# A change to a kernel

A Trainium2 kernel in Tile for eight cores. Each change is traced through the code before it is run; then its result is given, and at the end why.

## The inputs

From the reference program:

~~~python
D_MODEL = 2048
BATCH = 1
SEQ = 256
DEPTH = 1
CHUNK = 64
HEAD_DIM = 64
D_MIX = D_MODEL
A_WIDTH = D_MIX // 4
B_WIDTH = D_MIX // 4
C_WIDTH = D_MIX // 4
D_WIDTH = D_MIX - A_WIDTH - B_WIDTH - C_WIDTH
A_HEADS = A_WIDTH // HEAD_DIM
B_HEADS = B_WIDTH // HEAD_DIM
C_HEADS = C_WIDTH // (2 * HEAD_DIM)
A_DECAY_LORA = 64
A_ICLR_LORA = 64
A_GATE_LORA = 128
B_LEFT_CHUNKS = 8
B_BAND = (B_LEFT_CHUNKS + 1) * CHUNK
REL_CLIP = 128
T5_BUCKETS = 32
T5_MAX_DIST = 128
Q_BLOCK = 128
CONV_WIDTH = 3
N_GROUPS = 4
EXPERTS_PER_GROUP = 8
N_EXPERTS = N_GROUPS * EXPERTS_PER_GROUP
TOP_K_IN_GROUP = 2
EXPERT_HIDDEN = 256
RMS_EPS = 1e-6
RWKV_GN_EPS = 64e-5
SUBLN_EPS = 1e-5
NEG_INF = -1e30
A_COLS = 3 * A_WIDTH + A_DECAY_LORA + A_ICLR_LORA + A_GATE_LORA
B_COLS = 3 * B_WIDTH
C_COLS = 3 * C_WIDTH
D_COLS = 3 * D_WIDTH
IN_COLS = A_COLS + B_COLS + C_COLS + D_COLS
kernel_name = "hybrid_parallel_heads_streaming_encoder"
~~~

The reference program's inputs, by name, type and shape, before any split over the cores:

~~~text
x: bfloat16 [1, 256, 2048]
w_in: bfloat16 [1, 2048, 6400]
w_out: bfloat16 [1, 2048, 2048]
norm_mix: bfloat16 [1, 2048]
norm_ffn: bfloat16 [1, 2048]
norm_final: bfloat16 [2048]
rwkv_mu: bfloat16 [1, 1792]
rwkv_w0: bfloat16 [1, 512]
rwkv_w2: bfloat16 [1, 64, 512]
rwkv_a0: bfloat16 [1, 512]
rwkv_a2: bfloat16 [1, 64, 512]
rwkv_g2: bfloat16 [1, 128, 512]
rwkv_k_k: bfloat16 [1, 512]
rwkv_k_a: bfloat16 [1, 512]
rwkv_r_k: bfloat16 [1, 8, 64]
rwkv_gn_w: bfloat16 [1, 512]
rwkv_gn_b: bfloat16 [1, 512]
band_rel_bias: bfloat16 [1, 8, 257]
t5_rel_bias: bfloat16 [32, 4]
diff_lambda_q1: bfloat16 [1, 64]
diff_lambda_k1: bfloat16 [1, 64]
diff_lambda_q2: bfloat16 [1, 64]
diff_lambda_k2: bfloat16 [1, 64]
diff_subln_w: bfloat16 [1, 128]
conv_w: bfloat16 [1, 3, 512]
router_group_w: bfloat16 [1, 2048, 4]
router_group_b: bfloat16 [1, 4]
router_expert_w: bfloat16 [1, 2048, 32]
router_expert_b: bfloat16 [1, 32]
expert_w_gate: bfloat16 [1, 32, 2048, 256]
expert_w_up: bfloat16 [1, 32, 2048, 256]
expert_w_down: bfloat16 [1, 32, 256, 2048]
~~~

## The kernel

This version passes the check below.

~~~python
import math
import numpy as np
from concourse import bass, mybir
BF = mybir.dt.bfloat16
F32 = mybir.dt.float32
ALU = mybir.AluOpType
ACT = mybir.ActivationFunctionType
AX = mybir.AxisListType
C = ("core_a", "core_b", "hbm")
DBG = {}
GROUP = [list(range(8))]
def input_shard_spec():
    return {
        "w_out": (None, None, C),
        "norm_ffn": (None, C),
        "rwkv_w0": (None, C),
        "rwkv_a0": (None, C),
        "rwkv_k_k": (None, C),
        "rwkv_k_a": (None, C),
        "rwkv_r_k": (None, C, None),
        "rwkv_gn_w": (None, C),
        "rwkv_gn_b": (None, C),
        "rwkv_w2": (None, None, C),
        "rwkv_a2": (None, None, C),
        "rwkv_g2": (None, None, C),
        "conv_w": (None, None, C),
        "router_group_w": (None, C, None),
        "router_expert_w": (None, C, None),
        "expert_w_gate": (None, C, None, None),
        "expert_w_up": (None, C, None, None),
        "expert_w_down": (None, C, None, None),
    }
def _t5_bucket(rel):
    ret = 16 if rel > 0 else 0
    n = abs(rel)
    if n < 8:
        return ret + n
    large = 8 + int(np.float32(np.log(np.float32(n) / np.float32(8))) / np.float32(math.log(16.0)) * np.float32(8))
    return ret + min(large, 15)
def _consts():
    i = np.arange(128)
    s, t = i[:, None], i[None, :]
    same = lambda b: (s // b) == (t // b)
    cols = []
    cols.append(np.eye(128))
    cols.append((s + t == 127) * 1.0)
    cols.append((same(64) & (s < t)) * 1.0)
    cols.append((same(64) & (s <= t)) * 1.0)
    cols.append((same(16) & (s < t)) * 1.0)
    cols.append((same(32) & ~same(16) & (s < t)) * 1.0)
    cols.append((same(64) & ~same(32) & (s < t)) * 1.0)
    cols.append((same(16) & (s > t)) * 1.0)
    cols.append((s < t) * 1.0)
    cols.append((s // 8 == t // 8) * 1.0)
    rep = np.zeros((128, 128)); rep[:8] = (np.arange(8)[:, None] == (t % 8))
    cols.append(rep)
    neg = np.zeros((128, 64)); neg[:64] = -1e30
    cols.append(neg)
    oh = np.zeros((384, 384))
    for m in range(383):
        d = 255 - m
        oh[min(max(d, -128), 128) + 128, m] = 1.0
        oh[257 + _t5_bucket(-d), m] = 1.0
    oh = oh.reshape(3, 128, 384).transpose(1, 0, 2).reshape(128, 1152)
    cols.append(oh)
    return np.concatenate(cols, 1)
def _core_consts():
    col = np.zeros((8, 128, 4)); row = np.zeros((8, 3, 128))
    for c in range(8):
        b = 1.0 if c < 4 else 0.0
        col[c, :, 0] = b; col[c, :, 1] = 1 - b
        col[c, 0, 2] = b; col[c, 1:33, 2] = 1 - b
        row[c, 0, :64] = 1.0; row[c, 0, 64:] = 1 - b
        row[c, 1, 64:] = b
        row[c, 2, :] = 1 - b
    return col.astype(np.float32), row.astype(np.float32).reshape(8, 384)
def kernel(tc, ins, outs):
    nc = tc.nc
    import ml_dtypes
    V, S, G, T = nc.vector, nc.scalar, nc.gpsimd, nc.tensor
    out = outs[0]
    pid = nc.partition_id()
    p4 = pid % 4
    cst_d = nc.inline_tensor(_consts().astype(ml_dtypes.bfloat16), name="cst")
    ccol_np, crow_np = _core_consts()
    ccol_d = nc.inline_tensor(ccol_np, name="ccol")
    crow_d = nc.inline_tensor(crow_np, name="crow")
    idt_d = nc.inline_tensor(np.eye(128).astype(ml_dtypes.bfloat16), name="idt")
    rv_d = nc.dram_tensor("rv_scratch", [2, 384], BF)
    def dbg(ap, name, shape, dt):
        if name in DBG:
            d = nc.dram_tensor(name, shape, dt)
            nc.sync.dma_start(out=d[:], in_=ap)
    def mm(o, l, r, start=True, stop=True):
        return T.matmul(o, lhsT=l, rhs=r, start=start, stop=stop, skip_group_check=True)
    def tt(o, a, b, op, e=V):
        return e.tensor_tensor(out=o, in0=a, in1=b, op=op)
    def ts(o, a, s1, s2, op0, op1=None, e=V):
        if op1 is None:
            return e.tensor_scalar(out=o, in0=a, scalar1=s1, scalar2=None, op0=op0)
        return e.tensor_scalar(out=o, in0=a, scalar1=s1, scalar2=s2, op0=op0, op1=op1)
    def stt(o, a, s, b, op0, op1, e=V):
        return e.scalar_tensor_tensor(out=o, in0=a, scalar=s, in1=b, op0=op0, op1=op1)
    MUL, ADD, SUB, MAX, POW = ALU.mult, ALU.add, ALU.subtract, ALU.max, ALU.pow
    with tc.sbuf_pool(name="sb", bufs=1) as sb, tc.sbuf_pool(name="wk", bufs=2) as wk, tc.psum_pool(name="ps", bufs=4) as ps, tc.psum_pool(name="pa", bufs=2) as pa:
        cnt = [0]
        def tile(shape, dt, name=None, pool=sb, **kw):
            cnt[0] += 1
            return pool.tile(shape, dt, name=name or f"t{cnt[0]}", **kw)
        def acc(tag="acc"):
            cnt[0] += 1
            return pa.tile([128, 512], F32, name=f"pa{cnt[0]}", tag=tag)
        def att():
            return acc("att")
        alt = [0]
        def acc4():
            alt[0] += 1
            return acc("acc" if alt[0] % 2 else "att")
        def sm(dt=F32):
            cnt[0] += 1
            return ps.tile([128, 512 if dt == F32 else 1024], dt, name=f"pm{cnt[0]}", tag="sm")
        mhalf = tile([128, 2], F32, "mhalf")
        V.memset(mhalf[:], -0.5)
        epsc = tile([128, 4], F32, "epsc")
        V.memset(epsc[:, 0:1], 64e-5)
        V.memset(epsc[:, 1:2], 1e-5)
        V.memset(epsc[:, 2:3], 0.5 * math.log(1e10))
        def rsq(a):
            tt(a, a, mhalf[:, 0:a.shape[1]], POW, e=G)
        x = tile([128, 2, 2048], BF, "x", tag="A")
        xr = ins["x"][0].rearrange("(a p) d -> p a d", p=128)
        prev = []
        def after(i_, dep):
            tc.add_manual_dep(i_.ins, dep.ins.name, mybir.DependencyInfo(mybir.DependencyClass.Sync, mybir.DependencyReason.DATA), reason="order")
            return i_
        def D(out, in_, lim=3, gate=None):
            i_ = nc.sync.dma_start(out=out, in_=in_)
            if gate is not None:
                after(i_, gate)
            if len(prev) >= lim:
                tc.add_manual_dep(i_.ins, prev[-lim].ins.name, mybir.DependencyInfo(mybir.DependencyClass.Sync, mybir.DependencyReason.DATA), reason="bounded prefetch")
            prev.append(i_)
        L = nc.sync.dma_start
        NR = 18
        rows = tile([32, 128], BF, "rows")
        G.memset(rows[:], 0.0)
        mu = ins["rwkv_mu"]
        lw = tile([128, 2, 64], BF, "lw")
        rb = tile([2, 384], BF, "rb")
        G.memset(rb[:], 0.0)
        lamr = tile([1, 4, 64], BF, "lamr")
        ccol = tile([128, 4], F32, "ccol")
        crow = tile([128, 3, 128], F32, "crow")
        wr = tile([128, 2, 36], BF, "wr")
        rbias = tile([128, 36], BF, "rbias")
        gm8 = tile([8, 256], BF, "gm8")
        G.dma_start(out=lw[0:64, 0], in_=ins["rwkv_w2"][0])
        G.dma_start(out=lw[64:128, 0], in_=ins["rwkv_a2"][0])
        G.dma_start(out=lw[:, 1], in_=ins["rwkv_g2"][0])
        G.dma_start(out=rb[0:2, 0:257], in_=ins["band_rel_bias"][0, bass.ds(p4 * 2, 2), :])
        for i in range(2):
            G.dma_start(out=rb[i:i + 1, 257:289], in_=ins["t5_rel_bias"][:, bass.ds(p4, 1)].rearrange("b h -> h b"), allow_slow_non_contiguous=True)
        for i, n in enumerate(("diff_lambda_q1", "diff_lambda_q2", "diff_lambda_k1", "diff_lambda_k2")):
            G.dma_start(out=lamr[:, i], in_=ins[n][:, :])
        G.dma_start(out=ccol[:], in_=ccol_d[bass.ds(pid, 1)].rearrange("o p f -> (o p) f"))
        G.dma_start(out=crow[:].rearrange("p a b -> p (a b)"), in_=crow_d[bass.ds(pid, 1), :].to_broadcast([128, 384]))
        idt = tile([128, 128], BF, "idt")
        nc.sync.dma_start(out=idt[:], in_=idt_d[:])
        ident = idt[:]
        gmr = tile([16, 128], BF, "gmr")
        S.dma_start(out=gmr[:], in_=ins["norm_mix"][0].rearrange("(k p) -> k p", p=128))
        for h in range(2):
            for a in range(2):
                D(x[:, a, 1024 * h:1024 * h + 1024], xr[:, a, 1024 * h:1024 * h + 1024])
        W = ins["w_in"][0].rearrange("(k p) c -> p k c", p=128)
        wT12 = tile([128, 2, 16, 128], BF, "wT12", tag="EF")
        wT1, wT2 = wT12[:, 0], wT12[:, 1]
        wT34 = tile([128, 16, 256], BF, "wT34", tag="D")
        wQK = tile([128, 2, 16, 128], BF, "wQK", tag="GH")
        wQ, wK = wQK[:, 0], wQK[:, 1]
        wV7 = tile([128, 2, 16, 128], BF, "wV7", tag="VT")
        wV, wT7 = wV7[:, 0], wV7[:, 1]
        cst = tile([128, 2624], BF, "cst")
        flip = cst[:, 128:256]
        D(wT1[:, :, 64:128], W[:, :, bass.ds(pid * 64 + 512, 64)])
        L(out=rows[0:1, 0:64], in_=mu[:, bass.ds(pid * 64, 64)])
        L(out=rows[0:1, 64:128], in_=mu[:, bass.ds(pid * 64 + 512, 64)])
        L(out=rows[1:2, 0:64], in_=mu[:, bass.ds(pid * 64 + 1024, 64)])
        L(out=rows[2:4, :], in_=mu[0, 1536:1792].rearrange("(a p) -> a p", p=128))
        D(wT1[:, :, 0:64], W[:, :, bass.ds(pid * 64, 64)])
        L(out=rows[4:5, 0:64], in_=ins["rwkv_w0"][:, :])
        L(out=rows[4:5, 64:128], in_=ins["rwkv_a0"][:, :])
        L(out=rows[6:7, 0:64], in_=ins["rwkv_k_k"][:, :])
        L(out=rows[7:8, 0:64], in_=ins["rwkv_k_a"][:, :])
        D(wT34[:], W[:, :, 1536:1792])
        L(out=rows[8:9, 0:64], in_=ins["rwkv_r_k"][0])
        L(out=rows[9:10, 0:64], in_=ins["rwkv_gn_w"][:, :])
        L(out=rows[10:11, 0:64], in_=ins["rwkv_gn_b"][:, :])
        L(out=rows[11:14, 64:128], in_=ins["conv_w"][0])
        L(out=rows[14:15, :], in_=ins["diff_subln_w"][:, :])
        L(out=rows[15:17, :], in_=ins["norm_ffn"][0].rearrange("(a p) -> a p", p=128))
        D(cst[:], cst_d[:])
        D(wT2[:, :, 0:64], W[:, :, bass.ds(pid * 64 + 1024, 64)])
        D(wT2[:, :, 64:128], W[:, :, bass.ds(pid * 64 + 4864, 64)])
        bco = pid * 128 + (pid // 4) * 1024 + 1792
        D(wQ, W[:, :, bass.ds(bco, 128)])
        D(wK, W[:, :, bass.ds(bco + 512, 128)])
        D(wV, W[:, :, bass.ds(bco + 1024, 128)])
        D(wT7[:, :, 0:64], W[:, :, bass.ds(pid * 64 + 5376, 64)])
        D(wT7[:, :, 64:128], W[:, :, bass.ds(pid * 64 + 5888, 64)])
        L(out=wr[:, :, 0:4], in_=ins["router_group_w"][0].rearrange("(a p) e -> p a e", p=128))
        L(out=wr[:, :, 4:36], in_=ins["router_expert_w"][0].rearrange("(a p) e -> p a e", p=128))
        L(out=rbias[:, 0:4], in_=ins["router_group_b"][:, :].to_broadcast([128, 4]))
        L(out=rbias[:, 4:36], in_=ins["router_expert_b"][:, :].to_broadcast([128, 32]))
        L(out=gm8[:], in_=ins["norm_final"][:].rearrange("(b c) -> b c", b=8))
        xs = tile([128, 2, 256], BF, "xs")
        D(xs[:], xr[:, :, bass.ds(pid * 256, 256)])
        ones = tile([128, 128], F32, "ones")
        G.memset(ones[:], 1.0)
        onesb = tile([128, 128], BF, "onesb")
        G.memset(onesb[:], 1.0)
        identf = tile([128, 128], F32, "identf")
        G.tensor_copy(identf[:], ident)
        iot = tile([128, 128], F32, "iot")
        G.iota(iot[:], [[1, 128]], base=0, channel_multiplier=0, allow_small_or_imprecise_dtypes=True)
        cent = tile([64, 64], F32, "cent")
        ts(cent[:], ident[0:64, 0:64], 1.0 / 64, None, SUB, e=G)
        pt = sm(BF)
        T.transpose(pt[:, 0:16], gmr[:], ident[0:16, 0:16])
        gmix = tile([128, 16], F32, "gmix")
        ts(gmix[:], pt[:, 0:16], 1.0, None, SUB)
        xhi = tile([128, 16, 256], BF, "xhi", tag="B")
        xlo = tile([128, 16, 256], BF, "xlo", tag="Cc")
        for kk in range(0, 16, 2):
            cnt[0] += 1
            pt = (ps if kk % 4 else pa).tile([128, 1024], BF, name=f"px{cnt[0]}", tag="sm" if kk % 4 else ("acc", "att")[kk // 4 % 2])
            for j in range(2):
                for a in range(2):
                    T.transpose(pt[:, j * 256 + a * 128:j * 256 + a * 128 + 128], x[:, a, (kk + j) * 128:(kk + j + 1) * 128], ident)
            S.copy(xhi[:, kk:kk + 2].rearrange("p a b -> p (a b)"), pt[:, 0:512])
            for k in (kk, kk + 1):
                ts(xlo[:, k], pt[:, (k - kk) * 256:(k - kk) * 256 + 256], gmix[:, k:k + 1], None, MUL)
        xsq = tile([128, 2, 2048], BF, "xsq", tag="Y")
        scr = tile([128, 8, 256], F32, "scr", tag="SCR")
        ssx4 = tile([128, 2, 2], F32, "ssx4")
        for h in range(2):
            for a in range(2):
                S.activation(xsq[:, a, 1024 * h:1024 * h + 1024], x[:, a, 1024 * h:1024 * h + 1024], ACT.Square, accum_out=ssx4[:, a, h:h + 1])
        ssx = tile([128, 2], F32, "ssx")
        tt(ssx[:], ssx4[:, :, 0], ssx4[:, :, 1], ADD)
        rsx = tile([128, 2], F32, "rsx")
        def diag_bcast(r, P, get=None, gate=None):
            dg = tile([128, 2, 128], F32, "dg", tag="t", pool=wk)
            for a in range(2):
                ts(dg[:, a], identf[:], r[:, a:a + 1], None, MUL)
            q = (get or sm)()
            m = mm(q[0:P, 0:256], ones[:, 0:P], dg[:].rearrange("p a b -> p (a b)"))
            if gate is not None:
                after(m, gate)
            return q[0:P, 0:256]
        def rstd_bcast(sq, P, sc, eps, op=ADD, get=None, gate=None, gate2=None):
            q = (get or sm)()
            for a in range(2):
                m = mm(q[:, a:a + 1], sq[:, a * 128:a * 128 + 128], ones[0:P, 0:1])
                if gate is not None:
                    after(m, gate)
            r = tile([128, 2], F32)
            ts(r[:], q[:, 0:2], sc, eps, MUL, op)
            rsq(r[:])
            return diag_bcast(r, P, get, gate2)
        ts(rsx[:], ssx[:], 1.0 / 2048, 1e-6, MUL, ADD)
        rsq(rsx[:])
        lastmm = [None]
        def proj(wt, c0, lo=True, get=acc):
            p = get()
            for k in range(16):
                last = mm(p[:, 0:256], wt[:, k, c0:c0 + 128], xhi[:, k], k == 0, not lo and k == 15)
            if lo:
                for k in range(16):
                    last = mm(p[:, 0:256], wt[:, k, c0:c0 + 128], xlo[:, k], False, k == 15)
            lastmm[0] = last
            return p
        def shift_mix(p, name):
            t = tile([128, 257], F32, name) if name == "t2" else tile([128, 257], F32, name, pool=wk, tag="t")
            G.memset(t[:, 0:1], 0.0)
            tt(t[:, 1:257], p[:, 0:256], rb_[:], MUL)
            d = tile([128, 256], F32, name + "d", pool=wk, tag="d")
            tt(d[:], t[:, 0:256], t[:, 1:257], SUB)
            return t, d
        ysend = tile([128, 2, 2, 256], BF, "ysend")
        h64 = slice(0, 64)
        p1 = proj(wT1, 0)
        p3 = proj(wT34, 0)
        t3last = lastmm[0]
        pt = sm(BF)
        for j in range(3):
            after(T.transpose(pt[:, 2 * j:2 * j + 2], rb[:, j * 128:j * 128 + 128], ident[0:2, 0:2]), t3last)
        bsrc = tile([128, 3, 2], BF, "bsrc")
        ts(bsrc[:, 0:2], pt[:, 0:4].rearrange("p (a b) -> p a b", a=2), ccol[:, 0:1], None, MUL)
        ts(bsrc[:, 2], pt[:, 4:6], ccol[:, 2:3], None, MUL)
        p2 = proj(wT2, 0, get=att)
        t2last = lastmm[0]
        pr = sm()
        for j in range(3):
            brm = mm(pr[0:2, 0:384], bsrc[:, j], cst[:, 1472 + 384 * j:1472 + 384 * j + 384], j == 0, j == 2)
            after(brm, t2last)
        rvs = tile([2, 384], BF, "rvs")
        V.tensor_copy(rvs[:], pr[0:2, 0:384])
        G.dma_start(out=rv_d[:, :], in_=rvs[:])
        hk = tile([128, 2, 256], BF, "hk")
        G.dma_start(out=hk[:], in_=bass.AP(rv_d, 0, [[1, 128], [384, 2], [1, 256]]))
        pq = proj(wQ, 0, get=att)
        qlast = lastmm[0]
        pk = proj(wK, 0)
        klast = lastmm[0]
        rb_ = scr[:, 0]
        V.tensor_copy(rb_[:], diag_bcast(rsx, 128, gate=t3last))
        pt = sm(BF)
        after(T.transpose(pt[:, 0:32], rows[:], ident[0:32, 0:32]), t3last)
        vec = tile([128, 32], F32, "vec")
        V.tensor_copy(vec[:], pt[:, 0:32])
        lwf = tile([128, 3, 64], F32, "lwf")
        G.memset(lwf[:, 0:2], 0.0)
        G.tensor_copy(lwf[0:64, 0], lw[0:64, 0])
        G.tensor_copy(lwf[64:128, 1], lw[64:128, 0])
        G.tensor_copy(lwf[:, 2], lw[:, 1])
        t1, d1 = shift_mix(p1, "t1")
        kf = tile([64, 256], F32, "kf", tag="kf")
        stt(kf[:], d1[64:128], vec[64:128, 0:1], t1[64:128, 1:257], MUL, ADD)
        t3, d3 = shift_mix(p3, "t3")
        wa = tile([128, 256], F32, "wa", tag="wa")
        stt(wa[:], d3[:], vec[:, 2:3], t3[:, 1:257], MUL, ADD)
        hb_ = tile([128, 1], F32, "hb")
        ts(hb_[:], vec[:, 4:5], 0.5, None, MUL)
        rf = tile([64, 256], F32, "rf", tag="rf")
        stt(rf[:], d1[0:64], vec[0:64, 0:1], t1[0:64, 1:257], MUL, ADD)
        S.activation(wa[0:64], wa[0:64], ACT.Tanh)
        pz = sm()
        after(mm(pz[:, 0:256], lwf[:, 0:2].rearrange("p a b -> p (a b)"), wa[:]), qlast)
        zt = tile([128, 256], F32, "zt", tag="zt")
        S.activation(zt[:], pz[:, 0:256], ACT.Tanh, bias=hb_[:], scale=0.5)
        lp = tile([1, 2, 64], F32, "lp")
        after(tt(lp[:], lamr[:, 0:2], lamr[:, 2:4], MUL), t3last)
        ls = tile([1, 2], F32, "ls")
        V.tensor_reduce(out=ls[:], in_=lp[:], axis=AX.X, op=ADD)
        pl = sm()
        after(mm(pl[:, 0:2], ones[0:1, :], ls[:]), qlast)
        le = tile([128, 2], F32, "le")
        S.activation(le[:], pl[:, 0:2], ACT.Exp)
        nl = tile([128, 1], F32, "nl")
        ts(nl[:], le[:, 1:2], -0.2, le[:, 0:1], ADD, SUB)
        beta = tile([128, 128], F32, "beta")
        stt(beta[:], crow[:, 2], nl[:], crow[:, 1], MUL, ADD)
        t2, d2 = shift_mix(p2, "t2")
        vf = scr[0:64, 1]
        stt(vf[:], d2[0:64], vec[0:64, 1:2], t2[0:64, 1:257], MUL, ADD)
        kk = scr[0:64, 2]
        ts(kk[:], kf[:], vec[0:64, 6:7], None, MUL)
        k2 = tile([64, 256], F32, "k2", tag="sq", pool=wk)
        S.activation(k2[:], kk[:], ACT.Square)
        tt(kk[:], kk[:], rstd_bcast(k2, 64, 1.0, 1e-24, MAX, gate=qlast, gate2=klast), MUL)
        ld = tile([64, 256], F32, "ld", tag="ld")
        cdec = -0.5 * math.exp(-0.5)
        ts(ld[:], zt[0:64], 1.0, cdec, ADD, MUL)
        af = tile([64, 256], F32, "af", tag="af")
        ts(af[:], zt[64:128], 0.5, 0.5, MUL, ADD)
        Lg = tile([64, 4, 64], F32, "Lg", tag="Lg")
        on = scr[0:64, 4]
        G.memset(on[:], 1.0)
        Lf = Lg[:].rearrange("p a b -> p (a b)")
        V.tensor_tensor_scan(out=Lf, data0=on[:], data1=ld[:], initial=0.0, op0=MUL, op1=ADD)
        Lc = tile([64, 4, 64], F32, "Lc", tag="Lc")
        tt(Lc[:], Lg[:], Lg[:, :, 31:32].to_broadcast([64, 4, 64]), SUB)
        Lp = tile([64, 256], F32, "Lp", tag="d", pool=wk)
        Lcf = Lc[:].rearrange("p a b -> p (a b)")
        tt(Lp[:], Lcf, ld[:], SUB, e=G)
        fd = tile([64, 3], F32, "fd")
        tt(fd[:], Lg[:, 1:4, 31], Lg[:, 0:3, 31], SUB, e=G)
        S.activation(fd[:], fd[:], ACT.Exp)
        Pc = tile([64, 256], F32, "Pc", tag="Pc")
        Pi = tile([64, 256], F32, "Pi", tag="Pi")
        Pp = tile([64, 256], F32, "Pp", tag="Pp")
        S.activation(Pi[:], Lcf, ACT.Exp, scale=-1.0)
        S.activation(Pp[:], Lp[:], ACT.Exp)
        S.activation(Pc[:], Lcf, ACT.Exp)
        RK = tile([128, 4, 256], F32, "RK", tag="RK")
        AR = tile([64, 2, 2, 128], F32, "AR", tag="AR")
        stt(AR[:, :, 0, :], kk[:].rearrange("p (a b) -> p a b", a=2), -1.0, Pp[:].rearrange("p (a b) -> p a b", a=2), MUL, MUL)
        tt(AR[:, :, 1, :], rf[:].rearrange("p (a b) -> p a b", a=2), Pc[:].rearrange("p (a b) -> p a b", a=2), MUL)
        bt = RK[0:64, 2]
        tt(bt, kk[:], af[:], MUL)
        tt(bt, bt, Pi[:], MUL)
        kp = RK[0:64, 0]
        ts(kp, af[:], 1.0, vec[0:64, 7:8], SUB, MUL)
        stt(kp, kp, 1.0, kf[:], ADD, MUL)
        kt = RK[0:64, 1]
        tt(kt, kp, Pi[:], MUL)
        qf = scr[:, 3]
        stt(qf[:], pq[:, 0:256], 0.125, rb_[:], MUL, MUL)
        pvv = acc()
        for a in range(2):
            o = pvv[:, a * 128:a * 128 + 128]
            for k in range(16):
                mm(o, xhi[:, k, a * 128:a * 128 + 128], wV[:, k], k == 0, False)
            for k in range(16):
                mm(o, xlo[:, k, a * 128:a * 128 + 128], wV[:, k], False, k == 15)
        kq = tile([128, 256], F32, "kq", tag="kq")
        tt(kq[:], pk[:, 0:256], rb_[:], MUL)
        bo = scr[0:64, 4]
        stt(bo[:], rf[:], vec[0:64, 8:9], kp, MUL, MUL)
        pb = pvv[:, 256:512]
        mm(pb[0:64, 0:256], ones[0:64, 0:64], bo[:])
        bon = scr[0:64, 5]
        tt(bon[:], pb[0:64, 0:256], vf[:], MUL)
        PPT = tile([128, 2, 2, 384], F32, "PPT", tag="PPT")
        sums = tile([128, 4], F32, "sums")
        nmx = tile([128, 4], F32, "nmx")
        Pn, PT, Ps, drs = [], [], [], []
        for i in range(2):
            hs = slice(64 * i, 64 * i + 64)
            q = att()
            mm(q[:, 0:128], qf[hs, 0:128], kq[hs, 0:128], True, False)
            mm(q[:, 0:128], flip, hk[:, i, 128:256], False, False)
            mm(q[:, 64:128], ident, cst[:, 1408:1472], False, True)
            mm(q[:, 128:384], qf[hs, 128:256], kq[hs, 0:256], True, False)
            mm(q[:, 128:384], flip, hk[:, i], False, False)
            mm(q[:, 320:384], ident, cst[:, 1408:1472], False, True)
            V.tensor_reduce(out=nmx[:, 2 * i:2 * i + 1], in_=q[:, 0:128], axis=AX.X, op=MAX, negate=True)
            V.tensor_reduce(out=nmx[:, 2 * i + 1:2 * i + 2], in_=q[:, 128:384], axis=AX.X, op=MAX, negate=True)
            P = PPT[:, 0, i]
            S.activation(P[:, 0:128], q[:, 0:128], ACT.Exp, bias=nmx[:, 2 * i:2 * i + 1], accum_out=sums[:, 2 * i:2 * i + 1])
            S.activation(P[:, 128:384], q[:, 128:384], ACT.Exp, bias=nmx[:, 2 * i + 1:2 * i + 2], accum_out=sums[:, 2 * i + 1:2 * i + 2])
            rc = tile([128, 2], F32, f"rc{i}")
            V.reciprocal(rc[:], sums[:, 2 * i:2 * i + 2])
            dr = tile([128, 2, 128], F32, f"dr{i}", tag="t", pool=wk)
            ts(dr[:, 0], identf[:], rc[:, 0:1], None, MUL)
            ts(dr[:, 1], identf[:], rc[:, 1:2], None, MUL)
            Ps.append(P)
            drs.append(dr)
        TZs = []
        AT = []
        for p in range(2):
            sl = slice(p * 128, p * 128 + 128)
            q1 = sm()
            mm(q1[:, 0:256], bt[:, sl], AR[:, p].rearrange("p a b -> p (a b)"))
            mm(q1[:, 256:384], AR[:, p, 0], bt[:, sl])
            q2 = sm()
            mm(q2[:, 0:256], kt[:, sl], AR[:, p].rearrange("p a b -> p (a b)"))
            MT = tile([128, 4, 128], F32, f"MT{p}", tag=f"MT{p}")
            tt(MT[:, 0:3], q1[:, 0:128].unsqueeze(1).to_broadcast([128, 3, 128]), cst[:, 512:896].rearrange("p (a b) -> p a b", a=3), MUL)
            Dm = tile([128, 128], F32, f"Dm{p}")
            tt(Dm[:], q1[:, 256:384], cst[:, 896:1024], MUL)
            tt(MT[:, 3], q1[:, 128:256], cst[:, 384:512], MUL)
            KT = tile([128, 2, 128], F32, f"KT{p}", tag=f"KT{p}")
            tt(KT[:], q2[:, 0:256].rearrange("p (a b) -> p a b", a=2), cst[:, 256:512].rearrange("p (a b) -> p a b", a=2), MUL)
            q3 = sm()
            mm(q3[:, 0:64], vf[:, sl], cent[:])
            T.transpose(q3[:, 64:128], AR[:, p, 0], identf[0:64, 0:64])
            T.transpose(q3[:, 128:192], bt[:, sl], identf[0:64, 0:64])
            T.transpose(q3[:, 192:256], kt[:, sl], identf[0:64, 0:64])
            TM = tile([128, 4, 64], F32, f"TM{p}", tag=f"TM{p}")
            S.copy(TM[:].rearrange("p a b -> p (a b)"), q3[:, 0:256])
            TZ = tile([128, 2, 2, 64], F32, f"TZ{p}")
            G.memset(TZ[:], 0.0)
            for h in range(2):
                hh = slice(64 * h, 64 * h + 64)
                V.tensor_copy(TZ[hh, h].rearrange("p a b -> p (a b)"), q3[hh, 128:256])
            AT.append((MT, Dm, KT, TM))
            TZs.append(TZ)
        X1 = []
        for p in range(2):
            MT, Dm, KT, TM = AT[p]
            q = sm()
            mm(q[:, 0:64], KT[:, 0], TM[:, 0])
            xa = tile([128, 2, 64], F32, f"X1{p}", tag=("Lg", "Lc")[p])
            S.copy(xa[:, 0], q[:, 0:64])
            G.tensor_copy(xa[:, 1], TM[:, 1])
            X1.append(xa)
        st = []
        for p in range(2):
            MT, Dm, KT, TM = AT[p]
            Tt = tile([128, 2, 128], F32, f"T1{p}", tag=f"Tn{p}", pool=wk)
            tt(Tt[:, 1], MT[:, 0], identf[:], ADD, e=G)
            st.append([Dm[:], MT[:, 0], Tt])
        for lev in range(4):
            for p in range(2):
                Dl, DT, Tt = st[p]
                q = sm()
                if lev < 3:
                    mm(q[:, 0:128], DT, Dl)
                if lev < 2:
                    mm(q[:, 128:256], Dl, DT)
                if lev > 0:
                    mm(q[:, 256:384], Dl, Tt[:, 1])
                    Tn = tile([128, 2, 128], F32, f"Tn{p}{lev}", tag=f"Tn{p}", pool=wk)
                if lev < 3:
                    w = 256 if lev < 2 else 128
                    Dn = tile([128, 2, 128], F32, f"Dn{p}{lev}", tag=f"Dn{p}", pool=wk)
                    S.copy(Dn[:].rearrange("p a b -> p (a b)")[:, 0:w], q[:, 0:w])
                    st[p][0], st[p][1] = Dn[:, 0], Dn[:, 1]
                if lev > 0:
                    tt(Tn[:, 1], q[:, 256:384], Tt[:, 1], ADD)
                    st[p][2] = Tn
        for p in range(2):
            Tt = st[p][2]
            q = sm()
            T.transpose(q[:, 0:128], Tt[:, 1], identf[:])
            S.copy(Tt[:, 0], q[:, 0:128])
        for lev in range(2):
            for p in range(2):
                MT = AT[p][0]
                Tt = st[p][2]
                q = sm()
                mm(q[:, 0:128], MT[:, 1 + lev], Tt[:, 0])
                Xs = tile([128, 128], F32, f"Xs{p}{lev}", tag=f"Xs{p}")
                S.copy(Xs[:], q[:, 0:128])
                q = sm()
                Tn = tile([128, 2, 128], F32, f"To{p}{lev}", tag=f"Tn{p}", pool=wk)
                mm(q[:, 128:256], Xs[:], Tt[:, 1])
                if lev == 0:
                    mm(q[:, 0:128], Tt[:, 1], Xs[:])
                    tt(Tn[:], q[:, 0:256].rearrange("p (a b) -> p a b", a=2), Tt[:], ADD)
                else:
                    tt(Tn[:, 1], q[:, 128:256], Tt[:, 1], ADD)
                st[p][2] = Tn
        UWs, QTs, MNs = [], [], []
        for p in range(2):
            MT, Dm, KT, TM = AT[p]
            q = sm()
            mm(q[:, 0:128], st[p][2][:, 1], X1[p][:].rearrange("p a b -> p (a b)"))
            UW = tile([128, 2, 64], F32, f"UW{p}", tag=("Pi", "Pp")[p])
            V.tensor_copy(UW[:].rearrange("p a b -> p (a b)"), q[:, 0:128])
            UWs.append(UW)
        for p in range(2):
            MT, Dm, KT, TM = AT[p]
            UW = UWs[p]
            qm = sm()
            TZ = TZs[p]
            mm(qm[0:64, 0:128].rearrange("p (a b) -> p a b", a=2), UW[:, 1], TZ[:, :, 0])
            for h in range(2):
                mm(qm[0:64, 128 + h * 64:192 + h * 64], TZ[:, h, 0], UW[:, 0], True, False)
                mm(qm[0:64, 128 + h * 64:192 + h * 64], TZ[:, h, 1], TM[:, 0], False, True)
            for h in range(2):
                c = 2 * p + h
                if c < 3:
                    MN = tile([64, 2, 64], F32, f"MN{c}")
                    ts(MN[:, 1], qm[0:64, 128 + h * 64:192 + h * 64], fd[:, c:c + 1], None, MUL)
                    if c > 0:
                        tt(MN[:, 0], qm[0:64, h * 64:h * 64 + 64], identf[0:64, 0:64], ADD)
                    MNs.append(MN)
            qq = sm()
            mm(qq[0:64, 0:128], UW[:, 1], MT[:, 3])
            QT = tile([64, 128], F32, f"QT{p}", tag=("ld", "af")[p])
            tt(QT[:], qq[0:64, 0:128], AR[:, p, 1], ADD)
            QTs.append(QT)
        Sst = [None, MNs[0][:, 1]]
        for c in (1, 2):
            q = sm()
            mm(q[0:64, 0:64], MNs[c][:, 0], Sst[c])
            Sn = tile([64, 64], F32, f"S{c + 1}")
            stt(Sn[:], q[0:64, 0:64], fd[:, c:c + 1], MNs[c][:, 1], MUL, ADD)
            Sst.append(Sn[:])
        py = sm()
        for p in range(2):
            MT, Dm, KT, TM = AT[p]
            o = p * 128
            mm(py[0:64, o:o + 128], UWs[p][:, 0], MT[:, 3], True, False)
            mm(py[0:64, o:o + 128], TM[:, 0], KT[:, 1], False, p == 9)
            for h in range(2):
                c = 2 * p + h
                if c > 0:
                    mm(py[0:64, o + 64 * h:o + 64 * h + 64], Sst[c], QTs[p][:, 64 * h:64 * h + 64], False, True)
        p4_ = proj(wT34, 128)
        t4, d4 = shift_mix(p4_, "t4")
        gl = tile([128, 256], F32, "gl", tag="gl")
        stt(gl[:], d4[:], vec[:, 3:4], t4[:, 1:257], MUL, ADD)
        S.activation(gl[:], gl[:], ACT.Tanh, scale=0.5)
        ts(gl[:], gl[:], 0.5, 0.5, MUL, ADD, e=G)
        pg = p4_[:, 256:512]
        mm(pg[0:64, 0:256], lwf[:, 2], gl[:])
        gf = scr[0:64, 6]
        S.copy(gf[:], pg[0:64, 0:256])
        vv = tile([128, 2, 2, 128], F32, "vv", tag="vv")
        for a in range(2):
            stt(vv[:, 0, a], pvv[:, a * 128:a * 128 + 128], rsx[:, a:a + 1], crow[:, 0], MUL, MUL)
            stt(vv[:, 1, a], pvv[:, a * 128:a * 128 + 128], rsx[:, a:a + 1], beta[:], MUL, MUL)
        for i in range(2):
            P, dr = Ps[i], drs[i]
            q = att()
            for j in range(3):
                mm(q[:, j * 128:j * 128 + 128], P[:, j * 128:j * 128 + 128], dr[:, min(j, 1)])
            pT = PPT[:, 1, i].rearrange("p (a b) -> p a b", a=3)
            S.copy(PPT[:, 1, i], q[:, 0:384])
            PT.append(pT)
        po = att()
        mm(po[:, 0:128], vv[:, 0, 0], PT[0][:, 0], True, False)
        mm(po[:, 0:128], vv[:, 1, 0], PT[1][:, 0], False, True)
        for i in range(2):
            for a in range(2):
                mm(po[:, 128:256], vv[:, i, a], PT[i][:, 1 + a], i == 0 and a == 0, i == 1 and a == 1)
        o2 = tile([128, 256], F32, "o2", tag="sq", pool=wk)
        S.activation(o2[:], po[:, 0:256], ACT.Square)
        po_s = tile([128, 256], F32, "po_s", tag="d", pool=wk)
        V.tensor_copy(po_s[:], po[:, 0:256])
        pm = rstd_bcast(o2, 128, 1.0 / 128, 1e-5, get=att)
        fc = tile([128, 256], F32, "fc", tag="kq")
        cf = tile([128, 1], F32, "cf")
        lam_init = 0.8 - 0.6 * math.exp(-0.3 * 0)
        stt(cf[:], vec[:, 14:15], 1.0 - lam_init, ccol[:, 1:2], MUL, MUL, e=V)
        ts(fc[:], pm, cf[:], ccol[:, 0:1], MUL, ADD)
        yB = po_s
        tt(yB[:], yB[:], fc[:], MUL)
        V.tensor_copy(ysend[:, 0, 0], yB[:])
        tt(ysend[:, 0, 1], yB[:], ysend[:, 0, 0], SUB)
        dbg(yB[:], "yB", [128, 256], F32)
        g1 = scr[0:64, 2]
        ts(g1[:], gf[:], vec[0:64, 9:10], None, MUL)
        b1 = scr[0:64, 1]
        stt(b1[:], bon[:], vec[0:64, 10:11], gf[:], ADD, MUL)
        y2 = tile([64, 256], F32, "y2", tag="sq", pool=wk)
        S.activation(y2[:], py[0:64, 0:256], ACT.Square)
        yA = tile([64, 256], F32, "yA", tag="Pc")
        tt(yA[:], py[0:64, 0:256], g1[:], MUL)
        rs2 = rstd_bcast(y2, 64, 1.0 / 64, 64e-5)
        tt(yA[:], yA[:], rs2, MUL)
        tt(ysend[0:64, 1, 0], yA[:], b1[:], ADD)
        tt(yA[:], yA[:], b1[:], ADD, e=G)
        tt(ysend[0:64, 1, 1], yA[:], ysend[0:64, 1, 0], SUB)
        dbg(yA[:], "yA", [64, 256], F32)
        rb2 = tile([128, 256], F32, "rb2", tag="sq", pool=wk)
        tt(rb2[64:128], rb_[64:128], rb_[64:128], MUL, e=G)
        p7 = proj(wT7, 0)
        hi = slice(64, 128)
        bs = t2[64:128, 1:257]
        cs = scr[:, 7]
        tt(cs[hi], p7[0:64, 0:256], rb2[hi], MUL)
        u = tile([128, 258], F32, "u")
        G.memset(u[hi, 0:2], 0.0)
        tt(u[hi, 2:258], p7[hi, 0:256], cs[hi], MUL)
        yD = scr[:, 7]
        S.activation(yD[hi], u[hi, 0:256], ACT.Copy, scale=vec[hi, 11:12])
        stt(yD[hi], u[hi, 1:257], vec[hi, 12:13], yD[hi], MUL, ADD)
        stt(yD[hi], u[hi, 2:258], vec[hi, 13:14], yD[hi], MUL, ADD)
        tt(yD[hi], yD[hi], bs, MUL)
        S.copy(ysend[hi, 1, 0], yD[hi])
        tt(ysend[hi, 1, 1], yD[hi], ysend[hi, 1, 0], SUB)
        dbg(yD[64:128], "yD", [64, 256], F32)
        wg = [tile([128, 16, 256], BF, f"wg{e}", tag=f"wg{e}" if e < 3 else "EF") for e in range(4)]
        wu = [tile([128, 16, 256], BF, f"wu{e}", tag=f"wu{e}" if e < 3 else "GH") for e in range(4)]
        wd = [tile([128, 2, 2048], BF, f"wd{e}", tag=("B", "Cc", "D", "VT")[e]) for e in range(4)]
        pre = []
        for e in range(4):
            for (t, n) in ((wg, "expert_w_gate"), (wu, "expert_w_up")):
                for h in range(2):
                    pre.append((t[e][:, 8 * h:8 * h + 8, :], ins[n][0, e].rearrange("(k p) h -> p k h", p=128)[:, 8 * h:8 * h + 8, :]))
        wo = tile([128, 8, 2, 256], BF, "wo", tag="A")
        wor = ins["w_out"][0]
        D(wo[:, :, 1, :], wor[512:1536, :].rearrange("(c p) n -> p c n", p=128))
        D(wo[0:64, :, 0, :], wor[0:512, :].rearrange("(c p) n -> p c n", p=64))
        D(wo[64:128, :, 0, :], wor[1536:2048, :].rearrange("(c p) n -> p c n", p=64))
        for (o, i_) in pre:
            D(o, i_)
        yall = tile([128, 2, 8, 2, 256], BF, "yall", tag="Y")
        with tc.collective(replica_groups=GROUP, shared_outs=[yall[:]], sems=2) as cc:
            for i in range(2):
                n = cc.remote_dma_broadcast_einops(yall[:, i].rearrange("p r a f -> p r (a f)"), ysend[:, i].rearrange("p a f -> p (a f)"), remote_sem=cc.sems[i], repeat="R p f -> S p R f")
            for i in range(2):
                cc.wait_inc(cc.sems[i], n, acquire=[yall[:, i]])
        wrf = tile([128, 2, 36], F32, "wrf")
        for a in range(2):
            ts(wrf[:, a], wr[:, a], vec[:, 15 + a:16 + a], None, MUL, e=G)
        x1 = tile([128, 2, 256], F32, "x1", tag="AR")
        x1T = tile([128, 2, 256], F32, "x1T", tag="MT0")
        sqx = tile([128, 2, 256], BF, "sqx", tag="zt")
        gT = tile([128, 2, 256], BF, "gT", tag="kf")
        pxs = [acc(), acc()]
        for i in range(2):
            for b in range(2):
                for r in range(8):
                    for j in range(2):
                        mm(pxs[b][:, 0:256], wo[:, r, 1 - i, b * 128:b * 128 + 128], yall[:, i, r, j], i == 0 and r == 0 and j == 0, i == 1 and r == 7 and j == 1)
                if i == 0:
                    for a in range(2):
                        mm(pxs[b][:, a * 128:a * 128 + 128], xs[:, a, b * 128:b * 128 + 128], ident, False, False)
        ql = sm()
        for b in range(2):
            V.tensor_copy(x1T[:, b], pxs[b][:, 0:256])
            S.activation(sqx[:, b], x1T[:, b], ACT.Square)
            ts(gT[:, b], x1T[:, b], vec[:, 15 + b:16 + b], None, MUL)
        for t in range(2):
            for b in range(2):
                mm(ql[:, 37 * t:37 * t + 36], x1T[:, b, t * 128:t * 128 + 128], wrf[:, b], b == 0, b == 1)
            for b in range(2):
                mm(ql[:, 37 * t + 36:37 * t + 37], sqx[:, b, t * 128:t * 128 + 128], onesb[:, 0:1], b == 0, b == 1)
        lsend = tile([128, 74], F32, "lsend", tag="rf")
        V.tensor_copy(lsend[:], ql[:, 0:74])
        gsend = tile([128, 2, 256], BF, "gsend", tag="gl")
        q = sm(BF)
        for t in range(2):
            for b in range(2):
                T.transpose(q[:, t * 256 + b * 128:t * 256 + b * 128 + 128], gT[:, b, t * 128:t * 128 + 128], ident)
        S.copy(gsend[:].rearrange("p t f -> p (t f)"), q[:, 0:512])
        q = sm()
        for t in range(2):
            for b in range(2):
                T.transpose(q[:, t * 256 + b * 128:t * 256 + b * 128 + 128], x1T[:, b, t * 128:t * 128 + 128], identf[:])
        S.copy(x1[:].rearrange("p t f -> p (t f)"), q[:])
        dbg(x1[:], "x1", [128, 2, 256], F32)
        yg = tile([128, 5280], BF, "gall", tag="Y")
        gab = yg[:, 0:4096].rearrange("p (r f) -> p r f", r=8)
        lgall = yg[:, 4096:5280].bitcast(F32).rearrange("p (r f) -> p r f", r=8)
        with tc.collective(replica_groups=GROUP, shared_outs=[yg[:]], sems=2) as cc:
            n = cc.remote_dma_broadcast_einops(lgall, lsend[:], remote_sem=cc.sems[0], repeat="R p f -> S p R f")
            n = cc.remote_dma_broadcast_einops(gab, gsend[:].rearrange("p t f -> p (t f)"), remote_sem=cc.sems[1], repeat="R p f -> S p R f")
            cc.wait_inc(cc.sems[0], n, acquire=[lgall])
            lall = lgall.rearrange("p r (t f) -> p t f r", t=2)
            lg = tile([128, 2, 37], F32, "lg")
            for t in range(2):
                red = V.tensor_reduce(out=lg[:, t], in_=lall[:, t], axis=AX.X, op=ADD)
            for e in range(4):
                for h in range(2):
                    D(wd[e][:, h, :], ins["expert_w_down"][0, e, 128 * h:128 * h + 128, :], gate=red)
            rs3 = tile([128, 2], F32, "rs3")
            ts(rs3[:], lg[:, :, 36], 1.0 / 2048, 1e-6, MUL, ADD)
            rsq(rs3[:])
            gmx = tile([128, 2], F32, "gmx")
            top = tile([128, 2, 8], F32, "top")
            em = tile([128, 2, 32], F32, "em")
            gme = tile([128, 2, 4], F32, "gme")
            gsum = tile([128, 2], F32, "gsum")
            ex = tile([128, 2, 32], F32, "ex")
            comb = tile([128, 2, 32], F32, "comb")
            ngm = tile([128, 2], F32, "ngm")
            gj = tile([128, 2, 4], F32, "gj")
            nv1 = tile([128, 2], F32, "nv1")
            den = tile([128, 2], F32, "den")
            mx4 = tile([128, 2], F32, "mx4")
            msk = tile([128, 2], F32, "msk")
            mskb = tile([128, 2], BF, "mskb")
            for t in range(2):
                stt(lg[:, t, 0:36], lg[:, t, 0:36], rs3[:, t:t + 1], rbias[:], MUL, ADD)
            V.tensor_reduce(out=gmx[:], in_=lg[:, :, 0:4], axis=AX.X, op=MAX)
            for t in range(2):
                ts(gme[:, t], lg[:, t, 0:4], gmx[:, t:t + 1], None, ALU.is_ge)
            ts(gme[:], gme[:], 1.0, 1e30, SUB, MUL)
            tt(em[:].rearrange("p t (g e) -> p t g e", g=4), lg[:, :, 4:36].rearrange("p t (g e) -> p t g e", g=4), gme[:].unsqueeze(3).to_broadcast([128, 2, 4, 8]), ADD)
            for t in range(2):
                V.max(out=top[:, t], in_=em[:, t])
            V.tensor_reduce(out=mx4[:], in_=em[:, :, bass.ds(pid * 4, 4)], axis=AX.X, op=MAX)
            tt(mskb[:], mx4[:], top[:, :, 1], ALU.is_ge)
            pi = sm()
            mm(pi[:, 0:2], cst[:, 1024:1152], mskb[:], True, False)
            mm(pi[:, 1:2], onesb[:], mskb[:, 0:1], False, True)
            tt(msk[:], mx4[:], top[:, :, 1], ALU.is_ge)
            idx = tile([128, 2], F32, "idx")
            V.tensor_copy(idx[:], pi[:, 0:2])
            pc = sm()
            for t in range(2):
                mm(pc[0:1, 0:1], mskb[:, t:t + 1], onesb[:, 0:1], t == 0, t == 1)
            cnti = tile([1, 1], mybir.dt.int32, "cnti")
            V.tensor_copy(cnti[:], pc[0:1, 0:1])
            valb = tile([128, 2, 6], BF, "valb")
            V.tensor_copy(valb[:, :, 4], rs3[:])
            tt(valb[:, :, 5], rs3[:], valb[:, :, 4], SUB)
            cc.wait_inc(cc.sems[1], n, acquire=[gab])
        def weights():
            ts(ngm[:], gmx[:], -1.0, None, MUL)
            ts(nv1[:], top[:, :, 0], -1.0, None, MUL)
            tt(den[:], top[:, :, 1], top[:, :, 0], SUB)
            S.activation(den[:], den[:], ACT.Exp)
            for t in range(2):
                S.activation(gj[:, t], lg[:, t, 0:4], ACT.Exp, bias=ngm[:, t:t + 1], accum_out=gsum[:, t:t + 1])
                S.activation(ex[:, t], em[:, t], ACT.Exp, bias=nv1[:, t:t + 1])
                stt(comb[:, t], em[:, t], top[:, t, 1:2], ex[:, t], ALU.is_ge, MUL)
            stt(den[:], den[:], 1.0, gsum[:], ADD, MUL)
            V.reciprocal(den[:], den[:])
            for t in range(2):
                ts(valb[:, t, 0:4], comb[:, t, bass.ds(pid * 4, 4)], den[:, t:t + 1], None, MUL)
        dbg(comb[:], "comb", [128, 2, 32], F32)
        dbg(idx[:], "idx", [128, 2], F32)
        outp = tile([128, 2, 2048], BF, "outp", tag="A")
        def block(b):
            selT = tile([128, 2, 128], BF, f"selT{b}", tag=f"KT0")
            ib = idx
            if b:
                ib = tile([128, 2], F32, "idxb")
                ts(ib[:], idx[:], 128.0 * b, None, SUB)
            for t in range(2):
                ts(selT[:, t], iot[:], ib[:, t:t + 1], msk[:, t:t + 1], ALU.is_equal, MUL)
            q = sm(BF)
            for t in range(2):
                T.transpose(q[:, t * 128:t * 128 + 128], selT[:, t], ident)
            sel = tile([128, 2, 128], BF, f"sel{b}", tag=f"KT1")
            S.copy(sel[:].rearrange("p a b -> p (a b)"), q[:, 0:256])
            q = sm()
            for j in range(2):
                for t in range(2):
                    mm(q[:, 0:128], valb[:, t, 4 + j:5 + j].to_broadcast([128, 128]), selT[:, t], j == 0 and t == 0, j == 1 and t == 1)
            rsl = tile([128, 128], F32, f"rsl{b}", tag=f"TM0")
            V.tensor_copy(rsl[:], q[:, 0:128])
            xg = tile([128, 16, 128], BF, f"xg{b}", tag="PPT")
            for kk_ in range(0, 16, 4):
                q = sm()
                for j in range(4):
                    k = kk_ + j
                    for t in range(2):
                        mm(q[:, j * 128:j * 128 + 128], gab[:, k // 2, t * 256 + (k % 2) * 128:t * 256 + (k % 2) * 128 + 128], selT[:, t], t == 0, t == 1)
                tt(xg[:, kk_:kk_ + 4], q[:].rearrange("p (a b) -> p a b", a=4), rsl[:].unsqueeze(1).to_broadcast([128, 4, 128]), MUL)
            if b == 0:
                weights()
            q = sm()
            for e in range(4):
                for t in range(2):
                    mm(q[:, e * 128:e * 128 + 128], valb[:, t, e:e + 1].to_broadcast([128, 128]), selT[:, t], t == 0, t == 1)
            cmb = tile([128, 4, 128], F32, f"cmb{b}", tag=f"MT1")
            S.copy(cmb[:].rearrange("p a b -> p (a b)"), q[:])
            hT = tile([128, 4, 2, 128], BF, f"hT{b}", tag=f"vv")
            for e in range(4):
                q = sm()
                for j in range(4):
                    w = wg if j < 2 else wu
                    h = j % 2
                    for k in range(16):
                        mm(q[:, j * 128:j * 128 + 128], w[e][:, k, h * 128:h * 128 + 128], xg[:, k], k == 0, k == 15)
                th = tile([128, 256], F32, f"th{b}{e % 2}", tag=f"Dn0", pool=wk)
                S.activation(th[:], q[:, 0:256], ACT.Tanh, scale=0.5)
                stt(th[:], th[:], 1.0, q[:, 0:256], ADD, MUL)
                uw = tile([128, 2, 128], F32, f"uw{b}{e % 2}", tag=f"Dn1", pool=wk)
                stt(uw[:], q[:, 256:512].rearrange("p (a b) -> p a b", a=2), 0.5, cmb[:, e].unsqueeze(1).to_broadcast([128, 2, 128]), MUL, MUL)
                tt(hT[:, e].rearrange("p a b -> p (a b)"), th[:], uw[:].rearrange("p a b -> p (a b)"), MUL, e=G)
            oc = tile([128, 2048], BF, f"oc{b}", tag="RK")
            for n4 in range(4):
                p = acc4()
                for e in range(4):
                    for h in range(2):
                        mm(p[:], hT[:, e, h], wd[e][:, h, n4 * 512:n4 * 512 + 512], e == 0 and h == 0, e == 3 and h == 1)
                if n4 % 2:
                    V.tensor_copy(oc[:, n4 * 512:n4 * 512 + 512], p[:])
                else:
                    S.copy(oc[:, n4 * 512:n4 * 512 + 512], p[:])
            for t in range(2):
                for n4 in range(4):
                    p = acc4()
                    mm(p[:], sel[:, t], oc[:, n4 * 512:n4 * 512 + 512])
                    o = outp[:, t, n4 * 512:n4 * 512 + 512]
                    if b:
                        tt(o, p[:], o, ADD)
                    elif n4 % 2:
                        V.tensor_copy(o, p[:])
                    else:
                        S.copy(o, p[:])
        nsl = nc.values_load(cnti[:], min_val=0, max_val=256)
        block(0)
        with tc.If(nsl > 128):
            block(1)
        o = outp[:, :, bass.ds(pid * 256, 256)]
        tt(o, o, x1[:], ADD)
        dbg(outp[:], "outp", [128, 2, 2048], BF)
        rs = tile([128, 2, 8, 256], BF, "rs", tag="SCR")
        with tc.collective(replica_groups=GROUP, shared_outs=[rs[:]], sems=2) as cc:
            for t in range(2):
                n = cc.remote_dma_broadcast_einops(rs[:, t], outp[:, t], remote_sem=cc.sems[t], rearrange="R (S a) (b c) -> S (a b) R c", sizes={"a": 16, "b": 8})
            for t in range(2):
                cc.wait_inc(cc.sems[t], n, acquire=[rs[:, t]])
        pgm = sm()
        mm(pgm[:, 0:256], cst[0:8, 1280:1408], gm8[:])
        gam = tile([128, 256], F32, "gam", tag="wa")
        V.tensor_copy(gam[:], pgm[:, 0:256])
        bones = tile([128, 128], F32, "bones")
        G.tensor_copy(bones[:], cst[:, 1152:1280])
        fin = tile([128, 2, 256], BF, "fin", tag="rf")
        ssf = tile([128, 2], F32, "ssf")
        xf = tile([128, 256], F32, "xf", tag="kf")
        rsf = tile([128, 2], F32, "rsf")
        for t in range(2):
            p = acc4()
            for r in range(8):
                mm(p[:, 0:256], ident, rs[:, t, r], r == 0, r == 7)
            S.activation(xf[:], p[:, 0:256], ACT.Square, accum_out=ssf[:, t:t + 1])
            q = sm()
            mm(q[:, 0:1], bones[:], ssf[:, t:t + 1])
            ts(rsf[:, t:t + 1], q[:, 0:1], 1.0 / 2048, 1e-6, MUL, ADD)
            rsq(rsf[:, t:t + 1])
            stt(fin[:, t], p[:, 0:256], rsf[:, t:t + 1], gam[:], MUL, MUL)
        fall = tile([128, 2, 8, 256], BF, "fall", tag="Y")
        with tc.collective(replica_groups=GROUP, shared_outs=[fall[:]], sems=2) as cc:
            for t in range(2):
                n = cc.remote_dma_broadcast_einops(fall[:, t], fin[:, t], remote_sem=cc.sems[t], repeat="R p f -> S p R f")
            for t in range(2):
                cc.wait_inc(cc.sems[t], n, acquire=[fall[:, t]])
        for t in range(2):
            (nc.sync if t == 0 else nc.scalar).dma_start(
                out=out[0, t * 128:t * 128 + 128, :].rearrange("(r a) (b c) -> (a b) r c", a=16, b=8),
                in_=fall[:, t])
~~~

## The check

Each version is built for the chip and then run in the instruction-level simulator with its race detector on. The run must end, and the outputs must be finite and agree with the reference within bounds. A version can fail by a data race, a semaphore race, a deadlock, NaN or inf, wrong values, a read of memory that it has not written, or a refusal by the build. The simulator fills memory that was never written with NaN and refuses most reads of bytes that still belong to an earlier tile. Tile gives a tile its slot at its first write; tiles of one tag take their slots in the order in which the code first writes them, while other ready work may be reordered; a deadlock over slots is found when the kernel is built. The race detector takes semaphore waits and drains, with what follows from them, as order. Queue order serves between TensorE's matmuls and transposes, except in the row-tile case below; on another engine it does not order a compute instruction's write after an earlier compute instruction's read, whatever the distance. It also counts as data races, when nothing orders them, two engines on one PSUM bank and 32-partition quadrant, reads included; two matmuls from different row tiles of one tiling mode into one bank and quadrant; and two Pool instructions in which different Q7 cores both read or both write the same 16 partitions, the cores being counted from each operand's start partition. A wait on an engine's compute instruction covers its earlier compute instructions. Most reads of SBUF or PSUM bytes last written under another tensor's name are refused, padding included.

## Change 1, to the kernel above

~~~diff
--- before.py
+++ after.py
@@ -126,7 +126,7 @@
         V.memset(epsc[:, 1:2], 1e-5)
         V.memset(epsc[:, 2:3], 0.5 * math.log(1e10))
         def rsq(a):
-            tt(a, a, mhalf[:, 0:a.shape[1]], POW, e=G)
+            return tt(a, a, mhalf[:, 0:a.shape[1]], POW, e=G)
         x = tile([128, 2, 2048], BF, "x", tag="A")
         xr = ins["x"][0].rearrange("(a p) d -> p a d", p=128)
         prev = []
@@ -722,7 +722,9 @@
                     D(wd[e][:, h, :], ins["expert_w_down"][0, e, 128 * h:128 * h + 128, :], gate=red)
             rs3 = tile([128, 2], F32, "rs3")
             ts(rs3[:], lg[:, :, 36], 1.0 / 2048, 1e-6, MUL, ADD)
-            rsq(rs3[:])
+            pw = rsq(rs3[:])
+            hold = tile([128, 1], F32, "hold")
+            after(G.tensor_copy(hold[:], scr[:, 7, 0:1]), pw)
             gmx = tile([128, 2], F32, "gmx")
             top = tile([128, 2, 8], F32, "top")
             em = tile([128, 2, 32], F32, "em")
~~~

### Trace

1. The diff, in order.
 - Hunk 1: `rsq` now returns the Pool instruction from `tt(..., POW, e=G)`. No operand changes.
 - Hunk 2: the call on `rs3` is kept as `pw`. A new SBUF tile `hold` [128, 1] F32 (own tag, 4 bytes of data per partition) is added. A Pool `tensor_copy` reads `scr[:, 7, 0:1]` (tag "SCR"), writes `hold[:]`, and gets a Sync dependency on `pw`. No semaphore, PSUM bank or loop index changes.

2. Does the new return value break a caller? `tt` already returns the result of `e.tensor_tensor`, and `after(tt(lp[:], ...), t3last)` uses such a result through `.ins`. The other calls, `rsq(r[:])`, `rsq(rsx[:])` and `rsq(rsf[:, t:t + 1])`, drop it. `pw.ins.name` therefore exists, and hunk 1 changes no instruction.

3. Can the dependency close a cycle? It points from the copy back to `pw`, which is traced just before it on the same engine. `pw` needs `rs3`, which VectorE writes from `lg`; `lg` follows the first `cc.wait_inc`. Nothing needed by those steps reads `hold`. The edge goes forward only.

4. Can the late read of `scr` block the "SCR" slot? The pool has bufs=1, and the second tile of the tag is `rs`, first written in the third collective, after `block(0)` and the `outp` addition. The release of `scr` now waits for the copy, which sits in the second collective, and the copy needs nothing from `rs`. The slot is handed over later than before but still in code order. No deadlock arises here, and `scr` is still the owner when the copy reads.

5. Are engine and shapes legal? Source and destination are both [128, 1] F32 in SBUF, starting at partition 0. The Pool engine may read and write SBUF; only PSUM is barred to it. Slice 7, column 0 lies at byte 7 × 256 × 4 = 7168 of an 8192-byte row, inside the tile. Pool core k reads and writes its own 16 partitions, and `hold` has no other accessor.

6. Who writes the bytes read, partition by partition? Every view of `scr` is listed:
 - slice 0: `rb_ = scr[:, 0]`, 128 partitions;
 - slice 1: `vf`, later `b1`, partitions 0-63;
 - slice 2: `kk`, later `g1`, 0-63;
 - slice 3: `qf = scr[:, 3]`, 128 partitions;
 - slice 4: `on`, later `bo`, 0-63;
 - slice 5: `bon`, 0-63;
 - slice 6: `gf`, 0-63;
 - slice 7: `cs = scr[:, 7]` and `yD = scr[:, 7]`.

7. Do `cs` and `yD` cover all 128 partitions, as their unsliced names suggest? With `hi = slice(64, 128)`, the writes are `tt(cs[hi], p7[0:64, 0:256], rb2[hi], MUL)`, `S.activation(yD[hi], ...)`, two `stt(yD[hi], ...)` and `tt(yD[hi], yD[hi], bs, MUL)`. Each one writes partitions 64-127. In the first, the `0:64` belongs to the PSUM input, not to the output. No `memset` of slice 7 exists, and no neighbouring slice reaches byte 7168 of partitions 0-63, since slice 6 ends there.

8. The copy at partition 0 therefore reads a word with no writer under `scr`; partition 63 is the same. Partition 64 reads the last `yD` value, and so does partition 127. Half of the 128 words are unwritten. `scr` is the first tile of "SCR" and `rs` comes later, so no earlier tile of the tag supplied these bytes. The words hold the NaN fill.

9. Does it help that `hold` is never read? The output values do not depend on it, so numbers stay as they were. The check, however, counts a read of memory that the version has not written as a failure in itself, and the read executes on every core and every run. Whether dead code is removed at this layer is not shown by the printed lines; the copy is traced as an ordinary instruction.

10. Is the written half ordered? The last `yD[hi]` write is on VectorE and the copy on Pool. Tile follows the access to `scr` and places the wait. No race is found.

11. Weighing: the slot, dependency and engine checks close. One fault is certain on every schedule: 64 partitions of `scr[:, 7, 0:1]` are read with no write before them. The forecast is a failure as a read of never-written memory; a NaN report of the same words is the less likely label.

Verdict before the run: it reads memory that it has not written, or goes out of bounds (chance of passing: 5 in 100).

### Result

The version read memory that it had not written, or went out of bounds.

~~~text
concourse.bass_interp.WorkerFailure: Worker process crashed during simulation: 1 (exit code 1), 2 (exit code 1), 3 (exit code 1), 5 (exit code 1), 6 (exit code 1), 7 (exit code 1), 8 (exit code 1)
Worker 1 raised RuntimeError: Attempt to read data for sbuf tensor scr_269 (id: 35) accessed memory that's partially uninitialized
(The other workers' errors are in this exception's `raised`, and on stderr.)
~~~

## Trying a fix

Step 8 already found it: `scr_269`, named in worker 1's message, is `scr`, and its partitions 0-63 lack a writer at `scr[:, 7, 0:1]`. One repair is to read a fully written column; `qf` fills `scr[:, 3]`, and unlike slice 0 it has no other Pool reader.

~~~diff
--- before.py
+++ after.py
@@ -725,5 +725,5 @@
             pw = rsq(rs3[:])
             hold = tile([128, 1], F32, "hold")
-            after(G.tensor_copy(hold[:], scr[:, 7, 0:1]), pw)
+            after(G.tensor_copy(hold[:], scr[:, 3, 0:1]), pw)
             gmx = tile([128, 2], F32, "gmx")
             top = tile([128, 2, 8], F32, "top")
~~~

VectorE writes all 128 partitions of `scr[:, 3]` through `qf`, and nothing rewrites them before the copy. The late Pool read of `scr` and its dependency on `pw` stay. Both operands start at partition 0, so no Q7 core leaves its own 16 partitions. The remaining risk is the handover of tag "SCR" to `rs` in the third collective, but the release of `scr` waits for the copy, so the copy should be ordered before it. Chance of passing: 93 in 100.

The patched version passed the check.

The pass confirms that reading `scr[:, 3, 0:1]` closes the fault; it does not test the preference over slice 0, and the patched version was not run on a chip. The patch cures the unwritten read and keeps the dependency on `pw` and the late read of `scr`. It gives up slice 7 as the source. By the code, `scr[64:128, 7, 0:1]` into `hold[64:128]` would also read written words.

## Why change 1 failed

The deciding rule comes from the check's text and the message: a `tensor_copy` that reads unwritten SBUF bytes is refused, even when the result is unused. Before the change, every read of slice 7 was limited to `hi`, the partitions that were written.

On a chip (not run) the copy would put leftover bytes into `hold`, which nothing reads, so no output could change: only the checker objects.

The trace in hindsight. The forecast was right, and by the true cause. Steps 6 to 8 hold and decided it. The result settles step 9's doubt: the unused copy was not removed before it was checked. It also settles the closing doubt of step 11, since the refusal came as an uninitialized read rather than a NaN report. The patched version keeps the dependency and a late read of `scr`, and its pass bears out steps 3 and 4.

To carry over. When a change adds a read of a shared scratch tile, list the partitions that each write of that slice really covers; a full-width alias such as `yD = scr[:, 7]` says nothing about what was written.
